# A change to a kernel

A Trainium2 kernel in raw Bass. Each change is traced through the code before it is run; then its result is given, and at the end why.

## The inputs

From the reference program:

~~~python
D_MODEL = 2048
BATCH = 1
SEQ = 256
DEPTH = 1
GRID_W = 64
CTX_LEN = 256
D_MIX = D_MODEL
HEAD_DIM = 128
D_ATTN = D_MIX // 2
N_Q_HEADS = D_ATTN // HEAD_DIM
N_KV_HEADS = 2
Q_PER_KV = N_Q_HEADS // N_KV_HEADS
D_KV = N_KV_HEADS * HEAD_DIM
WINDOW = 128
BLOCK = 128
D_GMLP = D_MIX // 4
N_GMLP_HEADS = D_GMLP // HEAD_DIM
GMLP_CHUNK = 128
D_CONV = D_MIX - D_ATTN - D_GMLP
CONV_WIDTH = 31
Q_END = D_ATTN
K_END = Q_END + D_KV
V_END = K_END + D_KV
G_END = V_END + 2 * D_GMLP
D_IN = G_END + 2 * D_CONV
N_EXPERTS = 16
N_EXPERT_GROUPS = 4
EXPERTS_PER_GROUP = N_EXPERTS // N_EXPERT_GROUPS
TOP_K = 2
D_EXPERT = 1024
ROPE_THETA = 10000.0
EPS = 1e-6
NEG_INF = -1e30
kernel_name = 'hybrid_parallel_heads_dit_block'
_drawn_inputs = setup_inputs
def setup_inputs(seed: int = 0) -> dict:
    key = jax.random.key(seed)
    ks = jax.random.split(key, 26)
    f32 = jnp.float32
    D = D_MODEL
    def nrm(k, shape, s):
        return jax.random.normal(k, shape, f32) * s
    return {
        'x': nrm(ks[0], (BATCH, SEQ, D), 1.0),
        'c': nrm(ks[1], (BATCH, D), 1.0),
        'ctx': nrm(ks[2], (BATCH, CTX_LEN, D), 1.0),
        'c_ctx': nrm(ks[3], (D,), 1.0),
        'w_mod': nrm(ks[4], (DEPTH, D, 6 * D), 0.5 * D ** -0.5),
        'b_mod': nrm(ks[5], (DEPTH, 6 * D), 0.02),
        'norm_mix_g': 1.0 + nrm(ks[6], (DEPTH, D), 0.02),
        'norm_ffn_g': 1.0 + nrm(ks[7], (DEPTH, D), 0.02),
        'w_in': nrm(ks[8], (DEPTH, D, D_IN), D ** -0.5),
        'w_out': nrm(ks[9], (DEPTH, D_MIX, D), D_MIX ** -0.5),
        'q_norm_g': 1.0 + nrm(ks[10], (DEPTH, HEAD_DIM), 0.02),
        'k_norm_g': 1.0 + nrm(ks[11], (DEPTH, HEAD_DIM), 0.02),
        'attn_sink': nrm(ks[12], (DEPTH, N_Q_HEADS), 0.5),
        'gmlp_ln_g': 1.0 + nrm(ks[13], (DEPTH, D_GMLP), 0.02),
        'gmlp_ln_b': nrm(ks[14], (DEPTH, D_GMLP), 0.02),
        'gmlp_w_s': nrm(ks[15], (DEPTH, N_GMLP_HEADS, GMLP_CHUNK, GMLP_CHUNK), GMLP_CHUNK ** -0.5),
        'gmlp_b_s': 1.0 + nrm(ks[16], (DEPTH, N_GMLP_HEADS, GMLP_CHUNK), 0.02),
        'conv_w': nrm(ks[17], (DEPTH, CONV_WIDTH, D_CONV), CONV_WIDTH ** -0.5),
        'conv_b': nrm(ks[18], (DEPTH, D_CONV), 0.02),
        'conv_ln_g': 1.0 + nrm(ks[19], (DEPTH, D_CONV), 0.02),
        'conv_ln_b': nrm(ks[20], (DEPTH, D_CONV), 0.02),
        'w_router': nrm(ks[21], (D, N_EXPERTS), D ** -0.5),
        'router_bias': nrm(ks[22], (N_EXPERTS,), 0.01),
        'w_gate': nrm(ks[23], (DEPTH, N_EXPERTS, D, D_EXPERT), D ** -0.5),
        'w_up': nrm(ks[24], (DEPTH, N_EXPERTS, D, D_EXPERT), D ** -0.5),
        'w_down': nrm(ks[25], (DEPTH, N_EXPERTS, D_EXPERT, D), D_EXPERT ** -0.5),
    }
def setup_inputs(seed=0):
    import zlib
    import numpy as np
    out = dict(_drawn_inputs(seed))
    spreads = {}
    factors = {'norm_mix_g': 5.218,
     'q_norm_g': 24.207,
     'k_norm_g': 25.789,
     'attn_sink': 8.0,
     'gmlp_ln_g': 33.024,
     'gmlp_ln_b': 34.322,
     'gmlp_b_s': 32.171,
     'conv_b': 64.0,
     'conv_ln_g': 200.0,
     'conv_ln_b': 64.0,
     'norm_ffn_g': 8.0,
     'router_bias': 7.804}
    for name, (base, spread) in spreads.items():
        noise = np.random.default_rng([zlib.crc32(name.encode()), seed]).standard_normal(out[name].shape)
        drawn = base * np.exp(spread * noise) if base else spread * noise
        out[name] = __import__('jax').numpy.asarray(drawn.astype(out[name].dtype))
    for name, factor in factors.items():
        out[name] = (out[name] * factor).astype(out[name].dtype)
    return out
~~~

## The kernel

This version passes the check below. Parts that the changes do not touch are left out, as marked.

~~~python
from contextlib import ExitStack
import numpy as np
import concourse.bass as bass
from concourse import mybir
F32 = mybir.dt.float32
I32 = mybir.dt.int32
ALU = mybir.AluOpType
ACT = mybir.ActivationFunctionType
AX = mybir.AxisListType
P = 128
D = 2048
KT = D // P
SEQ = 256
TT = SEQ // P
HD = 128
NH, NKV = 8, 2
GRID_W = 64
CW = 31
PAD = CW // 2
NE, NG, EPG = 16, 4, 4
# ... lines 21 to 23 left out
N = 512
SLOTS = 8
PRE_SLOTS = 6
HALF = D // 2
# ... lines 28 to 39 stand in the diff
def make_schedule():
    seq = [("tok", 0), ("tok", 1)] + [("mod", 0, 0, c) for c in range(4)]
    seq += [("tok", 2), ("tok", 3), ("ext", 0, 0)] + [("mod", 0, 1, c) for c in range(4)] + [("ext", 0, 1)]
    for b in range(4):
# ... lines 44 to 48 left out
    after = {
        (KV_, 3): [("convsum",), ("qT", 0)], (Q1_, 0): [("convsq",), ("half", 0)], (Q1_, 1): [("kT",)], (V_, 2): [("qT", 1)],
    }
    halves = {2: 1, 5: 2}
# ... lines 53 to 69 left out
    gate = [("gate", k) for k in range(KT)]
    after = {(0, 0): [("bcast", 2), ("bcast", 3)], (0, 1): [("gated",), ("half", 3)], (1, 3): [("half", 4)],
             (3, 0): [("half", 5)] + gate[0:2], (3, 1): [("shift",), ("logits", 0)] + gate[2:4],
             (3, 2): [("logits", 1)] + gate[4:6], (3, 3): [("shift_rows",), ("logits", 2)] + gate[6:8]}
    for g in range(4):
        for c in range(4):
            seq.append(("wout", g, c))
# ... lines 77 to 84 stand in the diff
NUMBER = {s: n for n, s in enumerate(CHUNK_STEPS)}
def constants():
    p = np.arange(P)[:, None]
    c = np.arange(P)[None, :]
# ... lines 89 to 91 left out
    col = np.tile(np.arange(GRID_W, dtype=f), rows)
# ... lines 93 to 98 left out
    cand = np.arange(CAND)
    one = np.ones((P, 1))
    t = {
        "ident": p == c,
# ... lines 103 to 109 stand in the diff
        "blk_lo": (np.arange(P)[:, None] // NE) * BLK,
        "expert": np.arange(P)[:, None] % NE,
        "cand_lo": one * ((cand // NE) * BLK)[None],
        "g4": one * (np.arange(NG) - 2 * NG)[None],
# ... lines 114 to 117 left out
    at, cols = {}, 0
    for k, v in t.items():
        at[k] = (cols, v.shape[1])
# ... lines 121 to 125 left out
PARAM_AT, PARAMS = {}, 0
# ... lines 127 to 132 left out
def build(nc, x, ctx, params, consts, b_half, w_mix, w_half, w_gmod, w_in, w_out, w_gate, w_up, w_down, out):
    with ExitStack() as stack:
        def sb(name, shape, dt=F32):
            return stack.enter_context(nc.sbuf_tensor(name, shape, dt))
        def sem(name):
            return stack.enter_context(nc.semaphore(name))
# ... lines 139 to 146 stand in the diff
        silu_c = sb("silu_c", [P, KT, 32])
        modcol = sb("modcol", [P, 5, KT, 2])
        scale_mix = sb("scale_mix", [P, KT, 2])
        scale_ffn = sb("scale_ffn", [P, KT])
# ... lines 151 to 154 left out
        rs_tok = sb("rs_tok", [P, 2 * TT])
        rope = sb("rope", [P, 4, TT, HD])
        work = sb("work", [P, 1024])
        heads = sb("heads", [P, 1024])
        yT = sb("yT", [P, 4, SEQ + 2 * PAD])
        bufA = sb("bufA", [P, 1024])
# ... lines 161 to 170 stand in the diff
            if at >= CONST_COLS:
                return heads[:, at - CONST_COLS:at - CONST_COLS + n]
            return const[:, at:at + n]
        def par(name):
            at, n = PARAM_AT[name]
            return param[:, at:at + n]
        ident, ones = k_("ident"), k_("ones")
        qk_gain = par("qk_gain").rearrange("p (i d) -> p i d", i=2)
        sink, rbias = par("sink"), par("rbias")
        gm_gb = par("gm_gb").rearrange("p (i n) -> p i n", i=2)
        w_sT = par("w_sT").rearrange("p (h q) -> p h q", h=4)
# ... lines 182 to 201 stand in the diff
        probsT = yT_flat[:, 0:4 * SEQ].rearrange("p (k t) -> p k t", k=4)
        cand = yT_flat[:, 0:4 * CAND].rearrange("p (t i c) -> p t i c", t=TT, i=2)
        candT = yT_flat[0:CAND, 256:768].rearrange("c (t i p) -> c t i p", t=TT, i=2)
        job = yT_flat[:, 768:768 + 4 * JOBS].rearrange("p (i t j) -> p i t j", i=2, t=TT)
# ... lines 206 to 208 left out
        gate_b = early[:, 0, :]
# ... lines 210 to 216 left out
        half_slots = ring[:, PRE_SLOTS:SLOTS, :].rearrange("p s (h n) -> p (s h) n", h=2)
        ps = stack.enter_context(nc.psum_tensor("ps", [P, 8, N], F32))
        Z = [ps[:, i, :] for i in range(4)]
# ... lines 220 to 227 stand in the diff
        half_in = [sem(f"half_in{i}") for i in range(HALF_SLOTS)]
        bias_in, half_zero = sem("bias_in"), sem("half_zero")
        half_step, half_done, half_saved = sem("half_step"), sem("half_done"), sem("half_saved")
        shift_done = sem("shift_done")
        gate_done, gate_saved = sem("gate_done"), sem("gate_saved")
        half_scaled = sem("half_scaled")
        half_free = sem("half_free")
        landed = [sem(f"landed{i}") for i in range(SLOTS)]
        slot_free = sem("slot_free")
        zeroed = sem("zeroed")
        silu_done = sem("silu_done")
        sumsq_done, scaled, tokT_done = sem("sumsq_done"), sem("scaled"), sem("tokT_done")
        tokT_act, tokT_dve = sem("tokT_act"), sem("tokT_dve")
        row_done, row_saved, ext_done, modcol_saved = (sem(s) for s in (
            "row_done", "row_saved", "ext_done", "modcol_saved"))
        scale_done, nT_ready, nC_ready = sem("scale_done"), sem("nT_ready"), sem("nC_ready")
        a_saved, g_saved, conv_done = (sem(s) for s in ("a_saved", "g_saved", "conv_done"))
        csum_done, centred, csq_saved, csq_done, cnorm = (sem(s) for s in (
            "csum_done", "centred", "csq_saved", "csq_done", "cnorm"))
        conv_saved = sem("conv_saved")
        sq_saved, qk_read, v_saved, rope_done, headT_done, headT_saved = (sem(s) for s in (
            "sq_saved", "qk_read", "v_saved", "rope_done", "headT_done", "headT_saved"))
        score_done, neg_max, exp_done, den_done, probs_done, pT_done, pT0_saved, pT1_saved, pv_done, pv_saved = (
            sem(s) for s in ("score_done", "neg_max", "exp_done", "den_done", "probs_done", "pT_done",
                             "pT0_saved", "pT1_saved", "pv_done", "pv_saved"))
        gelu_v, v_ready, spatial_done, mixed_saved, gelu_u, gated, gatedT_done, gatedT_saved = (
            sem(s) for s in ("gelu_v", "v_ready", "spatial_done", "mixed_saved", "gelu_u", "gated",
                             "gatedT_done", "gatedT_saved"))
        bcast_done, bcast_saved = sem("bcast_done"), sem("bcast_saved")
        h_ready, hT_done, hT_saved, hsq_done, wr_ready = (sem(s) for s in (
            "h_ready", "hT_done", "hT_saved", "hsq_done", "wr_ready"))
        logit_done, logit_saved, score_saved, rbias_row, mask_ready, pos_done, cand_ready, candT_done = (
            sem(s) for s in ("logit_done", "logit_saved", "score_saved", "rbias_row", "mask_ready",
# ... lines 261 to 278 stand in the diff
        def job_place(i):
            return (i + PRE_SLOTS) % SLOTS
        def slot(n):
# ... lines 282 to 284 left out
        def used(g):
            return used_chunk(NUMBER["win", g, 12])
# ... lines 287 to 291 left out
        def link(ins):
            dve_count[0] += 1
            ins.then_inc(dve_step, 1)
            nc.vector.wait_ge(dve_step, dve_count[0])
        @block.sync
        def _(sp):
            sp.dma_start(param[:, 0:FIRST_PARAMS], params[:, 0:FIRST_PARAMS]).then_inc(par_in, 16)
            sp.dma_start(const[:], consts[:, 0:CONST_COLS]).then_inc(const_in, 16)
            for n, (kind, *at) in enumerate(CHUNK_STEPS):
                sp.wait_ge(slot_free, n + 1)
# ... lines 302 to 306 left out
                elif kind == "wout":
                    src = w_out[at[0] * 4 + at[1]]
                else:
# ... lines 310 to 316 stand in the diff
                    if i == 0:
                        sp.wait_ge(half_step, HALF_SLOTS + 6 * KT)
                    sp.wait_ge(slot_free, j * JCH + used_job(i - SLOTS))
# ... lines 320 to 322 left out
            for q in (0, 1, 3, 2):
                if q == 3:
                    sp.wait_ge(last_part, 2)
                else:
                    sp.wait_ge(out_ready, q + 1)
                t, h = q // 2, q % 2
                sp.dma_start(out[t * P:(t + 1) * P, h * 1024:(h + 1) * 1024],
                             tokens[:, t, h * 1024:(h + 1) * 1024]).then_inc(out_sent, 16)
            sp.wait_ge(out_sent, 64)
        @block.gpsimd
        def _(pool):
# ... lines 334 to 344 left out
            def start_half(i):
                pool.wait_ge(half_free, i + 1)
                pool.memset(halves[:, i % 2, :], 0.0).then_inc(half_zero, 1)
                pool.wait_ge(half_zero, i + 1)
                pool.dma_start(halves[0:1, i % 2, :], b_half[:, i * HALF:(i + 1) * HALF]).then_inc(bias_in, 16)
# ... lines 350 to 354 left out
            pool.memset(small[:, 60:61], 0.0).then_inc(half_free, 2)
            pool.memset(small[:, 59:60], 0.0).then_inc(half_step, HALF_SLOTS)
            for m in range(HALF_SLOTS):
                load_rows(m)
            for m in range(FIRST):
# ... lines 360 to 362 left out
                total = halves[:, 0, :]
                pool.tensor_tensor(total, total, half_slots[:, m % HALF_SLOTS, :], ALU.add).then_inc(half_step, 1)
                pool.wait_ge(half_step, HALF_SLOTS + m + 1)
# ... lines 366 to 377 stand in the diff
            pool.tensor_tensor(y, y, gate_b[:, 1024:2048], ALU.mult).then_inc(last_part, 1)
            pool.wait_ge(last_part, 1)
            pool.tensor_tensor(o, o, y, ALU.add).then_inc(last_part, 1)
        @block.tensor
        def _(pe):
            pe.wait_ge(const_in, 16)
            pe.wait_ge(silu_done, 1)
            for step in SCHEDULE:
                kind = step[0]
# ... lines 387 to 612 left out
                elif kind == "logits":
# ... lines 614 to 621 left out
                    if g == 3:
                        mm.then_inc(logit_done, 1)
                elif kind == "route":
                    part = step[1]
                    if part == 1:
                        pe.wait_ge(mask_ready, 1)
                        mask = rt[:, 15]
                        pe.matmul(T[:, 0:NE], k_("before"), mask[:, 0, :], start=True, stop=True)
                        pe.matmul(T[:, NE:2 * NE], ones, mask[:, 0, :], start=True, stop=False)
                        pe.matmul(T[:, NE:2 * NE], k_("before"), mask[:, 1, :], start=False, stop=True)
# ... lines 632 to 644 stand in the diff
                                mm = pe.transpose(C[0][0:CAND, (2 * t + i) * P:(2 * t + i + 1) * P],
                                                  cand[:, t, i, :], ident)
                        mm.then_inc(candT_done, 1)
                    else:
                        pe.wait_ge(table_oh, 2)
                        for i in range(2):
                            for t in range(TT):
                                at = (i * TT + t) * JOBS
                                pe.matmul(Z[0][:, at:at + JOBS], candT[:, t, i, :], onehot_j[:],
                                          start=True, stop=True)
# ... lines 655 to 668 stand in the diff
                    before = sum(place(n) == at for n in range(NPRE))
                    pe.wait_ge(landed[at], j * (16 * JCH // SLOTS) + 16 * (before + i // SLOTS + 1))
                    return ring[:, at, :]
                pe.wait_ge(xg_ready, j + 1)
                for m, out_b in ((0, Gb), (1, Ub)):
                    if m == 1:
                        pe.wait_ge(bcast_saved, 8)
                    for i in range(8):
# ... lines 677 to 739 stand in the diff
                    experts(j, True)
                with pe.Else():
                    experts(j, False)
        @block.scalar
        def _(act):
            copy = nc.scalar.copy
# ... lines 746 to 785 left out
            def save_half(i):
                act.wait_ge(half_free, i + 3)
                if i < 2:
                    at = 64 * (i % 2)
                    copy(modrow[at:at + 64, 0, :], M[at:at + 64, :]).then_inc(half_saved, 1)
                else:
                    at = 8 * (i % 2)
# ... lines 793 to 799 left out
            def save_qT(g):
                act.wait_ge(headT_done, 3 if g else 1)
                for t in range(TT):
                    last = copy(qT[:, 4 * g:4 * g + 4, t * P:(t + 1) * P], S[t].rearrange("p (h t) -> p h t", h=4))
# ... lines 804 to 818 left out
            for q in range(4):
                last = act.activation(mixT[:, 12 + q, :], acc[:, q, :], ACT.Silu, bias=cv_b[:, q:q + 1],
                                      scale=cv_g[:, q:q + 1])
# ... lines 822 to 858 left out
            for i in range(4):
                act.wait_ge(bcast_done, i + 1)
                copy(gate_b[:, i * N:(i + 1) * N], M).then_inc(bcast_saved, 1)
            act.wait_ge(gatedT_done, 1)
            for t in range(TT):
                last = copy(mixT[:, 8:12, t * P:(t + 1) * P], (C[0] if t else T).rearrange("p (h t) -> p h t", h=4))
            last.then_inc(gatedT_saved, 1)
            save_half(3)
            for g in range(4):
# ... lines 868 to 874 left out
                for t in range(TT):
                    last = copy(hrT[:, 4 * g:4 * g + 4, t * P:(t + 1) * P], (T if t else C[0]).rearrange("p (k t) -> p k t", k=4))
                last.then_inc(hT_saved, 1)
                if g in (0, 2):
# ... lines 879 to 892 stand in the diff
                last.then_inc(silu_saved, 1)
                act.wait_ge(ehT_done, j + 1)
# ... lines 895 to 924 stand in the diff
            def rsqrt(y, v, tmp):
                link(ts(y.bitcast(I32), v.bitcast(I32), 1, None, ALU.logical_shift_right))
                link(ts(y.bitcast(I32), y.bitcast(I32), -1.0, float(0x5F3759DF), ALU.mult, ALU.add))
# ... lines 928 to 932 left out
            def save_tokT(t):
                for q in (0, 2):
                    dve.wait_ge(tokT_done, 4 * t + q + 1)
                    nc.vector.tensor_copy(nT[:, 4 * q:4 * q + 4, t * P:(t + 1) * P],
                                          Z[q].rearrange("p (k t) -> p k t", k=4)).then_inc(tokT_dve, 1)
            def save_modcol(b, p):
                at = slice(4 * b, 4 * b + 4)
                dve.wait_ge(ext_done, 2 * b + p + 1)
                tt(modcol[:, p, at], (T if p else M)[:, 0:8].rearrange("p (k r) -> p k r", r=2),
                   b_mix[:, p, at].unsqueeze(2).broadcast_to([P, 4, 2]), ALU.add).then_inc(modcol_saved, 1)
# ... lines 943 to 968 left out
            for b in range(4):
                at = slice(4 * b, 4 * b + 4)
# ... lines 971 to 999 left out
            def rotate(z, at, n_heads, table, t):
# ... lines 1001 to 1004 left out
                last = tt(o, zh, rope[:, table, t:t + 1, :].broadcast_to([P, n_heads, HD]), ALU.mult)
                for a, b in ((0, 64), (64, 0)):
                    last = tt(w[:, :, a:a + 64], zh[:, :, b:b + 64],
# ... lines 1008 to 1013 left out
            def rotate_q(idx, bank):
                if idx:
                    dve.wait_ge(headT_done, idx)
                for t in range(TT):
                    last = rotate(ps[:, bank + t, :], t * N, 4, 0, t)
# ... lines 1019 to 1064 left out
            for h in range(NH):
# ... lines 1066 to 1073 left out
                for t in range(TT):
                    last = ts(probs[:, t, :], probs[:, t, :], small[:, 4 + t:5 + t], None, ALU.mult)
# ... lines 1076 to 1095 left out
            for t in range(TT):
                last = tt(vbuf[:, t, :].rearrange("p (h d) -> p h d", h=4),
# ... lines 1098 to 1103 left out
            for g in range(4):
# ... lines 1105 to 1116 left out
                for t in range(TT):
                    last = tt(work[:, t * N:(t + 1) * N], ps[:, b + t, :], gate_b[:, g * N:(g + 1) * N], ALU.mult)
# ... lines 1119 to 1148 left out
            def first_max(values, numbers, n, mx, eq, low, hot):
                shape = [P, TT, n]
                link(nc.vector.tensor_reduce(mx, values, AX.X, ALU.max))
                link(tt(eq, values, mx.unsqueeze(2).broadcast_to(shape), ALU.is_equal))
                link(tt(eq, eq, numbers.unsqueeze(1).broadcast_to(shape), ALU.mult))
                link(nc.vector.tensor_reduce(low, eq, AX.X, ALU.min))
                link(tt(hot, numbers.unsqueeze(1).broadcast_to(shape), low.unsqueeze(2).broadcast_to(shape),
                        ALU.is_equal))
# ... lines 1157 to 1160 left out
            masked = rt[:, 10]
            link(ts(geq, ghot, BIG, -BIG, ALU.mult, ALU.add))
            m4 = masked.rearrange("p t (g e) -> p (t g) e", e=EPG)
            link(tt(m4, sel.rearrange("p t (g e) -> p (t g) e", e=EPG),
                    g1(9).unsqueeze(2).broadcast_to([P, 2 * NG, EPG]), ALU.mult))
            link(tt(m4, m4, g1(8).unsqueeze(2).broadcast_to([P, 2 * NG, EPG]), ALU.add))
# ... lines 1167 to 1189 stand in the diff
            for t in range(TT):
                tt(cand[:, t, 0, :].rearrange("p (b e) -> p b e", b=NBLK),
                   rt[:, 16, t:t + 1, :].broadcast_to([P, NBLK, NE]), lows, ALU.subtract)
                last = nc.vector.tensor_copy(cand[:, t, 1, :].rearrange("p (b e) -> p b e", b=NBLK),
# ... lines 1194 to 1214 stand in the diff
            dve.wait_ge(candT_done, 1)
# ... lines 1216 to 1252 stand in the diff
                    hidden_product(j, False)
                for t in range(TT):
                    for h in range(2):
                        dve.wait_ge(scattered, j * 4 + (2 * t + h + 1))
                        y = yacc[:, t, h, :]
                        tt(y, Yb[:, 2 * h:2 * h + 2, :].rearrange("p a n -> p (a n)"), y, ALU.add) \
                            .then_inc(summed, 1)
            dve.wait_ge(summed, jobs * 4 + 4)
            dve.wait_ge(bcast_saved, 8)
            ts(small[:, 33:34], small[:, 63:64], 1.0, None, ALU.mult).then_inc(y_done, 1)
# ... lines 1263 to 1268 left out
def kernel(**inputs):
# ... lines 1270 to 1282 left out
    small = {
# ... lines 1284 to 1312 left out
    for name, v in packed.items():
        v = np.ascontiguousarray(v, dtype=np.float32)
        arrays[name + "_dram"] = v
        args.append(nc.dram_tensor(name + "_dram", v.shape, F32, kind="ExternalInput").ap())
# ... lines 1317 to 1320 left out
~~~

## The check

Each version is built for the chip and then run in the instruction-level simulator with its race detector on. The run must end, and the outputs must be finite and agree with the reference within bounds. A version can fail by a data race, a semaphore race, a deadlock, NaN or inf, wrong values, a read of memory that it has not written, or a refusal by the build. The simulator fills memory that was never written with NaN and refuses most reads of bytes that still belong to an earlier tile.

## Change 1, to the kernel above

~~~diff
--- before.py
+++ after.py
@@ -28,12 +28,11 @@
 FIRST = 14
 HALF_SLOTS = 4
 CH = 2048
-BASE, REST = 64, 32
+BASE, REST = 32, 64
 BLK = BASE + REST
 NBLK = -(-SEQ // BLK)
 CAND = NBLK * NE
 JOBS = NE + (2 * SEQ - NE) // BLK + 1
-EARLY = 2
 JCH = 24
 GROUPS = [("a", 2560), ("g", 3072), ("q0", 0), ("kv", 1024), ("q1", 512), ("v", 2048), ("u", 1536)]
 A_, G_, Q0_, KV_, Q1_, V_, U_ = range(7)
@@ -77,8 +76,13 @@
             if g and c == 0:
                 seq.append(("hT", g - 1))
             seq += after.get((g, c), [])
-    seq += [("hT", 3)] + gate[8:9] + [("logits", 3)] + gate[9:13] + [("route", 1)] + gate[13:14]
-    return seq + [("route", 2)] + gate[14:15] + [("route", 3)] + gate[15:16]
+    seq += [("hT", 3)] + gate[8:9] + [("logits", 3)] + gate[9:13] + [("route", 1)] + gate[13:16]
+    for k in range(KT):
+        seq.append(("gather", k))
+        if k in (0, 2, 5):
+            seq.append(("route", 2 + (0, 2, 5).index(k)))
+        seq += [("gate_b", (k - 8) // 2)] * (k >= 8 and k % 2 == 0)
+    return seq
 SCHEDULE = make_schedule()
 CHUNK_STEPS = [s for s in SCHEDULE if s[0] in ("mod", "wout", "gate") or (s[0] == "win" and s[2] % 4 == 0)]
 NPRE = len(CHUNK_STEPS)
@@ -103,7 +107,10 @@
         "before": p < c,
         "mask0": np.where(c <= p, 0, -BIG),
         "mask1": np.where(c >= p, 0, -BIG),
-        "slots": one * np.arange(BLK)[None],
+        "slots": one * np.arange(2 * SEQ)[None],
+        "slots_a": one * (np.arange(P) % BASE)[None],
+        "slots_b": one * (BASE + np.arange(P) % REST)[None],
+        "before_c": p < (np.arange(CAND) % NE)[None],
         "jobno": one * np.arange(JOBS)[None],
         "sel": (p % 32 == np.arange(2)[None]),
         "spread": (p == 32 * (np.arange(N) // P)[None]),
@@ -139,8 +146,9 @@
         ring = sb("ring", [P, SLOTS, CH])
         const = sb("const", [P, CONST_COLS])
         param = sb("param", [P, PARAMS])
-        tokens = sb("tokens", [P, 2 * TT, D])
-        nT_all = sb("nT_all", [P, KT * 2 * SEQ])
+        big = sb("big", [P, 2 * TT * D + KT * 2 * SEQ + P])
+        tokens = big[:, 0:2 * TT * D].rearrange("p (t d) -> p t d", t=2 * TT)
+        nT_all = big[:, 2 * TT * D:]
         early = sb("early", [P, 2, D])
         halves = sb("halves", [P, 2, HALF])
         modrow = sb("modrow", [P, 2, N])
@@ -161,10 +169,10 @@
         bufB = sb("bufB", [P, 1024])
         probs = sb("probs", [P, 2, N])
         small = sb("small", [P, 64])
-        n_i = sb("n_i", [1, 2 * JOBS + 1], I32)
+        n_i = sb("n_i", [1, 3 * JOBS + 1], I32)
         hsq = sb("hsq", [P, TT, 4])
         onehot_j = sb("onehot_j", [CAND, JOBS])
-        vcol = sb("vcol", [CAND, 8])
+        vcol = sb("vcol", [CAND, 10])
         rrow = sb("rrow", [1, NE])
         def k_(name):
             at, n = CONST_AT[name]
@@ -182,20 +190,23 @@
         conv_cols = par("conv").rearrange("p (q n) -> p q n", q=4)
         wr = par("wr").rearrange("p (k e) -> p k e", k=KT)
         mixT = tokens[:, TT:2 * TT, :].rearrange("p a d -> p (a d)").rearrange("p (k t) -> p k t", k=KT)
-        nT = nT_all[:].rearrange("p (k t) -> p k t", k=KT)
-        yacc = nT_all[:, 0:TT * D].rearrange("p (t h n) -> p t h n", t=TT, h=2)
-        hrT = nT_all[:, TT * D:].rearrange("p (k t) -> p k t", k=KT)
-        tail = TT * D
+        nT = nT_all[:, 0:KT * 2 * SEQ].rearrange("p (k t) -> p k t", k=KT)
+        hrT = nT_all[:, TT * D:2 * TT * D].rearrange("p (k t) -> p k t", k=KT)
+        yacc = nT_all[:, TT * D + P:2 * TT * D + P].rearrange("p (t h n) -> p t h n", t=TT, h=2)
         def part(buf, at, n):
             return buf[:, at:at + n]
-        xg = part(nT_all, tail, KT * BLK).rearrange("p (k s) -> p k s", k=KT)
-        outs = part(nT_all, tail + 1536, D)
-        spread_T = part(nT_all, tail + 3584, 256).rearrange("p (t n) -> p t n", t=TT)
-        hT = [part(bufA, 0, 512), part(nT_all, tail + 3840, 256)]
-        silu_g = [part(work, 0, 512), part(bufA, 512, 256)]
-        hidden = [part(work, 512, 512), part(bufA, 768, 256)]
-        oh_in = part(bufB, 0, TT * BLK).rearrange("p (t s) -> p t s", t=TT)
-        oh_out = part(bufB, 256, TT * BLK).rearrange("p (t s) -> p t s", t=TT)
+        SORTED = TT * D
+        xg_all = big[:, SORTED:SORTED + KT * 2 * SEQ].rearrange("p (k s) -> p k s", k=KT)
+        oh_all = work[:].rearrange("p (t s) -> p t s", t=TT)
+        oh_more = bufB[:].rearrange("p (t s) -> p t s", t=TT)
+        spare, spare2 = early[:, 1, :], halves[:].rearrange("p i n -> p (i n)")
+        xg = part(spare, 0, KT * BLK).rearrange("p (k s) -> p k s", k=KT)
+        spread_T = [part(spare, 1536 + 256 * i, 256).rearrange("p (t n) -> p t n", t=TT) for i in range(2)]
+        outs = [part(spare2, 0, N), part(spare2, N, 2 * N).rearrange("p (h n) -> p h n", h=2)]
+        hT = [part(spare2, 3 * N, 256), part(bufA, 0, 512)]
+        silu_g = [part(bufA, 512, 256), part(work, 0, 512)]
+        hidden = [part(bufA, 768, 256), part(work, 512, 512)]
+        oh_out = [part(bufB, 256 * i, 256).rearrange("p (t s) -> p t s", t=TT) for i in range(2)]
         bc = probs[:].rearrange("p t n -> p (t n)")[:, 0:3 * SEQ].rearrange("p (i t) -> p i t", i=3)
         rt = heads[:, 0:24 * TT * NE].rearrange("p (i t e) -> p i t e", i=24, t=TT)
         yT_flat = yT[:].rearrange("p c t -> p (c t)")
@@ -220,8 +231,8 @@
         S = [ps[:, 4, :], ps[:, 5, :]]
         C = [ps[:, 2, :], ps[:, 3, :]]
         T, M = ps[:, 6, :], ps[:, 7, :]
-        Gb, Ub, Db = [ps[:, 0, :], ps[:, 1, 0:256]], [ps[:, 2, :], ps[:, 3, 0:256]], [ps[:, 0:2, :], ps[:, 2, :]]
-        Xb = Yb = ps[:, 4:8, :]
+        Gb, Ub, Db = [ps[:, 1, 0:256], ps[:, 0, :]], [ps[:, 3, 0:256], ps[:, 2, :]], [ps[:, 2, :], ps[:, 0:2, :]]
+        Yb = ps[:, 4:8, :]
         pair = {A_: 0, G_: 2, Q0_: 4, KV_: 0, Q1_: 4, V_: 0, U_: 4}
         par_in, const_in, tok_in, ctx_in, rest_in, misc_in = (sem(s) for s in (
             "par_in", "const_in", "tok_in", "ctx_in", "rest_in", "misc_in"))
@@ -261,18 +272,12 @@
                              "pos_done", "cand_ready", "candT_done"))
         count_saved, order_done, table_oh, table_done, table_ready, y_zeroed = (sem(s) for s in (
             "count_saved", "order_done", "table_oh", "table_done", "table_ready", "y_zeroed"))
-        oh_ready, gathered, xg_ready, silu_saved, hidden_ready = (sem(s) for s in (
-            "oh_ready", "gathered", "xg_ready", "silu_saved", "hidden_ready"))
+        oh_ready, gathered, sorted_saved, xg_ready, silu_saved, hidden_ready, shift_ready = (sem(s) for s in (
+            "oh_ready", "gathered", "sorted_saved", "xg_ready", "silu_saved", "hidden_ready", "shift_ready"))
         ehT_done, ehT_saved, o_act, o_dve, scattered, summed = (sem(s) for s in (
             "ehT_done", "ehT_saved", "o_act", "o_dve", "scattered", "summed"))
         y_done, last_part, out_ready, out_sent = (sem(s) for s in ("y_done", "last_part", "out_ready", "out_sent"))
         dve_step, spread_saved = sem("dve_step"), sem("spread_saved")
-        def save_outputs(eng, copy, odd, wide):
-            for q in (odd, 2 + odd):
-                if wide:
-                    copy(outs[BASE:BLK, q * N:(q + 1) * N], Db[1][REST * q:REST * (q + 1), :])
-                copy(outs[0:BASE, q * N:(q + 1) * N], Db[0][BASE * (q // 2):BASE * (q // 2 + 1), odd, :]) \
-                    .then_inc(o_dve if odd else o_act, 1)
         block = stack.enter_context(nc.Block())
         def place(n):
             return (n - NPRE) % PRE_SLOTS
@@ -310,7 +315,7 @@
                     src = w_gmod[at[0]]
                 sp.dma_start(slot(n), src).then_inc(landed[place(n)], 16)
             sp.wait_ge(table_ready, 1)
-            jobs = sp.value_load(n_i[0:1, 2 * JOBS:2 * JOBS + 1], min_val=1, max_val=JOBS - 1)
+            jobs = sp.value_load(n_i[0:1, 3 * JOBS:3 * JOBS + 1], min_val=1, max_val=JOBS - 1)
             with sp.Fori(0, jobs) as j:
                 e = sp.value_load(n_i[0:1, bass.ds(j, 1)], min_val=0, max_val=NE - 1)
                 for i in range(JCH):
@@ -366,12 +371,12 @@
                 load_rows(m + HALF_SLOTS)
             for m in range(FIRST + HALF_SLOTS, 5 * KT):
                 load_rows(m)
-            pool.wait_ge(slot_free, used(U_))
-            pool.memset(nT_all[:, 0:TT * D], 0.0).then_inc(y_zeroed, 1)
             for m in range(5 * KT, 6 * KT):
                 load_rows(m)
             for i in (6, 7):
                 start_half(i)
+            pool.wait_ge(logit_done, 1)
+            pool.memset(nT_all[:, TT * D + P:2 * TT * D + P], 0.0).then_inc(y_zeroed, 1)
             pool.wait_ge(y_done, 1)
             pool.wait_ge(bcast_saved, 8)
             y, o = yacc[:, 1, 1, :], tokens[:, 1, 1024:2048]
@@ -632,13 +637,16 @@
                         for t in range(TT):
                             mm = pe.matmul(T[0:CAND, 128:129], cand[:, t, 0, :], ones[:, 0:1],
                                            start=(t == 0), stop=(t == TT - 1))
-                        mm.then_inc(pos_done, 1)
+                        pe.wait_ge(shift_ready, 1)
+                        pe.matmul(T[:, 2 * NE:3 * NE], ones, rt[:, 18, 0, :], start=True, stop=True).then_inc(pos_done, 1)
                     elif part == 2:
                         pe.wait_ge(count_saved, 1)
                         pe.matmul(T[0:CAND, 0:2], k_("before")[0:CAND, 0:CAND], vcol[:, 0:2],
                                   start=True, stop=True)
+                        pe.matmul(T[0:CAND, 4:5], k_("before_c")[0:NE, :], vcol[0:NE, 8:9], start=True, stop=True)
                         pe.matmul(T[0:CAND, 2:4], ones[0:CAND, 0:CAND], vcol[:, 0:2], start=True, stop=True) \
                             .then_inc(order_done, 1)
+                    elif part == 3:
                         pe.wait_ge(cand_ready, 1)
                         for t in range(TT):
                             for i in range(2):
@@ -655,14 +663,27 @@
                         pe.matmul(Z[0][0:1, 256:256 + JOBS], k_("expert")[0:CAND, :], onehot_j[:],
                                   start=True, stop=True)
                         pe.matmul(Z[0][0:1, 256 + JOBS:256 + 2 * JOBS], vcol[:, 1:2], onehot_j[:],
+                                  start=True, stop=True)
+                        pe.matmul(Z[0][0:1, 256 + 2 * JOBS:256 + 3 * JOBS], vcol[:, 9:10], onehot_j[:],
                                   start=True, stop=True).then_inc(table_done, 1)
-            def gather(half):
-                for k in range(8 * half, 8 * half + 8):
+                elif kind == "gather":
+                    k = step[1]
+                    if k == 0:
+                        pe.wait_ge(oh_ready, 1)
+                    elif k > 1:
+                        pe.wait_ge(sorted_saved, k - 1)
                     for t in range(TT):
-                        mm = pe.matmul(Xb[:, k // 4, (k % 4) * BLK:(k % 4 + 1) * BLK],
-                                       tokens[:, t, k * P:(k + 1) * P], oh_in[:, t, :],
+                        mm = pe.matmul(S[k % 2], tokens[:, t, k * P:(k + 1) * P], oh_all[:, t, :],
                                        start=(t == 0), stop=(t == TT - 1))
-                mm.then_inc(gathered, 1)
+                    mm.then_inc(gathered, 1)
+                elif kind == "gate_b":
+                    i = step[1]
+                    if i == 0:
+                        pe.wait_ge(gate_saved, 1)
+                    elif i > 1:
+                        pe.wait_ge(bcast_saved, 3 + i)
+                    pe.matmul(C[i % 2], k_("spread")[:, i * P:(i + 1) * P], modrow[:, 0, :], start=True, stop=True) \
+                        .then_inc(bcast_done, 1)
             def experts(j, wide):
                 def arrived(i):
                     at = job_place(i)
@@ -677,63 +698,54 @@
                         w = arrived(8 * m + i).rearrange("p (k f) -> p k f", k=2)
                         for kk in range(2):
                             k = 2 * i + kk
-                            for f in range(2):
+                            for f in range(4):
                                 mm = pe.matmul(out_b[0][BASE * f:BASE * (f + 1), :], xg[:, k, 0:BASE],
-                                               w[:, kk, f * N:(f + 1) * N], start=(k == 0), stop=(k == KT - 1))
+                                               w[:, kk, f * 256:(f + 1) * 256], start=(k == 0), stop=(k == KT - 1))
                         for kk in range(2 * wide):
                             k = 2 * i + kk
-                            for f in range(4):
+                            for f in range(2):
                                 mm = pe.matmul(out_b[1][REST * f:REST * (f + 1), :], xg[:, k, BASE:BLK],
-                                               w[:, kk, f * 256:(f + 1) * 256], start=(k == 0), stop=(k == KT - 1))
+                                               w[:, kk, f * N:(f + 1) * N], start=(k == 0), stop=(k == KT - 1))
                         mm.then_inc(slot_free, 1)
-                pe.wait_ge(oh_ready, j + 2)
-                pe.wait_ge(summed, j * 4 + 4)
-                gather(0)
                 pe.wait_ge(hidden_ready, j + 1)
                 for i in range(1 + wide):
-                    for q in range(4 // (i + 1)):
+                    for q in range(2 * (i + 1)):
                         pe.transpose(Gb[i][:, q * P:(q + 1) * P], hidden[i][:, q * P:(q + 1) * P], ident)
-                for t in range(TT):
-                    mm = pe.transpose(Ub[0][0:BLK, t * P:(t + 1) * P], oh_out[:, t, :], ident)
+                    for t in range(TT):
+                        mm = pe.transpose(Ub[i][:, t * P:(t + 1) * P], oh_out[i][:, t, :], ident)
                 mm.then_inc(ehT_done, 1)
-                gather(1)
                 pe.wait_ge(ehT_saved, j + 1)
                 pe.wait_ge(spread_saved, j + 1)
                 for i in range(8):
                     w = arrived(16 + i)
-                    for q in (0, 2, 1, 3):
-                        mm = pe.matmul(Db[0][BASE * (q // 2):BASE * (q // 2 + 1), q % 2, :],
-                                       hT[0][:, (i % 4) * P + BASE * (i // 4):(i % 4) * P + BASE * (i // 4 + 1)],
+                    for q in range(4):
+                        mm = pe.matmul(Db[0][BASE * q:BASE * (q + 1), :],
+                                       hT[0][:, (i % 2) * P + BASE * (i // 2):(i % 2) * P + BASE * (i // 2 + 1)],
                                        w[:, q * N:(q + 1) * N], start=(i == 0), stop=(i == 7))
-                    for q in range(4 * wide):
-                        mm = pe.matmul(Db[1][REST * q:REST * (q + 1), :],
-                                       hT[1][:, (i % 2) * P + REST * (i // 2):(i % 2) * P + REST * (i // 2 + 1)],
+                    for q in (0, 2, 1, 3) if wide else ():
+                        mm = pe.matmul(Db[1][REST * (q // 2):REST * (q // 2 + 1), q % 2, :],
+                                       hT[1][:, (i % 4) * P + REST * (i // 4):(i % 4) * P + REST * (i // 4 + 1)],
                                        w[:, q * N:(q + 1) * N], start=(i == 0), stop=(i == 7))
                     mm.then_inc(slot_free, 1)
-                pe.wait_ge(xg_ready, j + 2)
-                rows_used = BLK if wide else BASE
+                pe.wait_ge(o_act, j + 1)
+                pe.wait_ge(summed, j * 4 + 4)
                 for t in range(TT):
                     for q in range(4):
-                        if t == 0:
-                            pe.wait_ge(o_dve if q % 2 else o_act, j * 2 + (q // 2 + 1))
-                        elif q % 2 == 0:
+                        if t == 1 and q % 2 == 0:
                             pe.wait_ge(summed, j * 4 + (5 + q // 2))
-                        mm = pe.matmul(Yb[:, q, :], spread_T[0:rows_used, t, :],
-                                       outs[0:rows_used, q * N:(q + 1) * N], start=True, stop=True)
+                        mm = pe.matmul(Yb[:, q, :], spread_T[0][BASE * q:BASE * (q + 1), t, :],
+                                       outs[0][BASE * q:BASE * (q + 1), :], start=True, stop=not wide)
+                        if not wide and q % 2:
+                            mm.then_inc(scattered, 1)
+                    if wide and t == 0:
+                        pe.wait_ge(o_dve, j + 1)
+                    for q in (0, 2, 1, 3) if wide else ():
+                        mm = pe.matmul(Yb[:, q, :], spread_T[1][REST * (q // 2):REST * (q // 2 + 1), t, :],
+                                       outs[1][REST * (q // 2):REST * (q // 2 + 1), q % 2, :], start=False, stop=True)
                         if q % 2:
                             mm.then_inc(scattered, 1)
             pe.wait_ge(table_ready, 1)
-            jobs = pe.value_load(n_i[0:1, 2 * JOBS:2 * JOBS + 1], min_val=1, max_val=JOBS - 1)
-            pe.wait_ge(oh_ready, 1)
-            gather(0)
-            gather(1)
-            for i in range(4):
-                if i == 0:
-                    pe.wait_ge(gate_saved, 1)
-                elif i > 1:
-                    pe.wait_ge(bcast_saved, 3 + i)
-                pe.matmul(C[i % 2], k_("spread")[:, i * P:(i + 1) * P], modrow[:, 0, :], start=True, stop=True) \
-                    .then_inc(bcast_done, 1)
+            jobs = pe.value_load(n_i[0:1, 3 * JOBS:3 * JOBS + 1], min_val=1, max_val=JOBS - 1)
             with pe.Fori(0, jobs) as j:
                 wide = pe.value_load(n_i[0:1, bass.ds(j + JOBS, 1)], min_val=0, max_val=1)
                 with pe.If(wide):
@@ -879,14 +891,22 @@
                     save_half(4 + g // 2)
             act.wait_ge(logit_saved, 1)
             act.activation(rt[:, 1], rt[:, 0], ACT.Sigmoid).then_inc(score_saved, 1)
+            act.wait_ge(gate_done, 1)
+            copy(modrow[:, 0, :], C[1]).then_inc(gate_saved, 1)
+            for k in range(KT):
+                act.wait_ge(gathered, k + 1)
+                act.activation(xg_all[:, k, :], S[k % 2], ACT.Identity, bias=modcol[:, 3, k, 0:1],
+                               scale=scale_ffn[:, k:k + 1]).then_inc(sorted_saved, 1)
+                if k >= 9 and k % 2:
+                    i = (k - 9) // 2
+                    act.wait_ge(bcast_done, 5 + i)
+                    copy(gate_b[:, i * N:(i + 1) * N], C[i % 2]).then_inc(bcast_saved, 1)
             act.wait_ge(table_ready, 1)
-            jobs = act.value_load(n_i[0:1, 2 * JOBS:2 * JOBS + 1], min_val=1, max_val=JOBS - 1)
-            def save_tokens(half):
-                for k in range(8 * half, 8 * half + 8):
-                    last = act.activation(xg[:, k, :], Xb[:, k // 4, (k % 4) * BLK:(k % 4 + 1) * BLK], ACT.Identity,
-                                          bias=modcol[:, 3, k, 0:1], scale=scale_ffn[:, k:k + 1])
-                return last
-            def job_evac(j, wide):
+            jobs = act.value_load(n_i[0:1, 3 * JOBS:3 * JOBS + 1], min_val=1, max_val=JOBS - 1)
+            def job_rows(at):
+                span = big[:, bass.ds(at + SORTED, KT * 2 * SEQ)].rearrange("p (k s) -> p k s", k=KT)
+                return copy(xg, span[:, :, 0:BLK]).then_inc(xg_ready, 1)
+            def job_evac(j, wide, at):
                 act.wait_ge(slot_free, j * JCH + used_job(7))
                 for i in range(1 + wide):
                     last = act.activation(silu_g[i], Gb[i], ACT.Silu)
@@ -895,30 +915,19 @@
                 for i in range(1 + wide):
                     last = copy(hT[i], Gb[i])
                 last.then_inc(ehT_saved, 1)
-                act.wait_ge(gathered, j * 2 + 3)
-                save_tokens(0)
-                act.wait_ge(gathered, j * 2 + 4)
-                save_tokens(1).then_inc(xg_ready, 1)
+                job_rows(at)
                 act.wait_ge(slot_free, j * JCH + used_job(23))
-                save_outputs(act, copy, 0, wide)
-            act.wait_ge(gate_done, 1)
-            copy(modrow[:, 0, :], C[1]).then_inc(gate_saved, 1)
-            act.wait_ge(gathered, 2)
-            save_tokens(0)
-            def save_gate(i):
-                act.wait_ge(bcast_done, 5 + i)
-                copy(gate_b[:, i * N:(i + 1) * N], C[i % 2]).then_inc(bcast_saved, 1)
-            save_gate(0)
-            save_gate(1)
-            save_tokens(1).then_inc(xg_ready, 1)
-            save_gate(2)
-            save_gate(3)
+                copy(outs[0], Db[0]).then_inc(o_act, 1)
+            at = act.value_load(n_i[0:1, 2 * JOBS:2 * JOBS + 1], min_val=0, max_val=2 * SEQ - 1)
+            act.wait_ge(sorted_saved, KT)
+            job_rows(at)
             with act.Fori(0, jobs) as j:
                 wide = act.value_load(n_i[0:1, bass.ds(j + JOBS, 1)], min_val=0, max_val=1)
+                at = act.value_load(n_i[0:1, bass.ds(j + 2 * JOBS + 1, 1)], min_val=0, max_val=2 * SEQ - 1)
                 with act.If(wide):
-                    job_evac(j, True)
+                    job_evac(j, True, at)
                 with act.Else():
-                    job_evac(j, False)
+                    job_evac(j, False, at)
         @block.vector
         def _(dve):
             tt, ts, stt = nc.vector.tensor_tensor, nc.vector.tensor_scalar, nc.vector.scalar_tensor_tensor
@@ -1167,23 +1176,41 @@
             first_max(masked, k_("e16"), NE, small[:, 0:2], rt[:, 11], small[:, 2:4], rt[:, 12])
             link(ts(rt[:, 11], rt[:, 12], -3 * BIG, None, ALU.mult))
             link(tt(masked, masked, rt[:, 11], ALU.add))
-            first_max(masked, k_("e16"), NE, small[:, 0:2], rt[:, 11], small[:, 2:4], rt[:, 13])
+            first_max(masked, k_("e16"), NE, small[:, 0:2], rt[:, 11], small[:, 4:6], rt[:, 13])
             mask, gates = rt[:, 15], rt[:, 14]
             link(tt(mask, rt[:, 12], rt[:, 13], ALU.add))
             for t in range(TT):
                 last = nc.vector.tensor_copy(cand[:, t, 0, :].rearrange("p (b e) -> p b e", b=NBLK),
                                              rt[:, 15, t:t + 1, :].broadcast_to([P, NBLK, NE]))
             last.then_inc(mask_ready, 1)
+            for i, n in ((2, 16), (4, 17)):
+                last = tt(rt[:, n], k_("e16").unsqueeze(1).broadcast_to([P, TT, NE]),
+                          small[:, i:i + 2].unsqueeze(2).broadcast_to([P, TT, NE]), ALU.is_gt)
+            link(last)
+            link(tt(rt[:, 16], rt[:, 16], rt[:, 17], ALU.add))
+            tt(rt[:, 18, 0, :], rt[:, 16, 0, :], rt[:, 16, 1, :], ALU.add).then_inc(shift_ready, 1)
+            dve.wait_ge(pos_done, 1)
+            pos = rt[:, 16]
+            link(nc.vector.tensor_copy(rt[:, 19], T[:, 0:2 * NE].rearrange("p (t e) -> p t e", t=TT)))
+            link(tt(rt[:, 17], rt[:, 19], T[:, 2 * NE:3 * NE].unsqueeze(1).broadcast_to([P, TT, NE]), ALU.add))
+            both = rt[:, 20:22]
+            link(tt(both, rt[:, 12:14], rt[:, 17:18].broadcast_to([P, 2, TT, NE]), ALU.mult))
+            place4 = small[:, 6:10].rearrange("p (i t) -> p i t", i=2)
+            link(nc.vector.tensor_reduce(place4, both, AX.X, ALU.add))
+            for t in range(TT):
+                ts(oh_all[:, t, :], k_("slots"), place4[:, 0, t:t + 1], rs_tok[:, t:t + 1], ALU.is_equal, ALU.mult)
+                last = ts(oh_more[:, t, :], k_("slots"), place4[:, 1, t:t + 1], rs_tok[:, t:t + 1],
+                          ALU.is_equal, ALU.mult)
+            link(last)
+            tt(oh_all, oh_all, oh_more, ALU.add).then_inc(oh_ready, 1)
+            link(nc.vector.tensor_copy(vcol[:, 8:9], T[0:CAND, 128:129]))
+            link(ts(vcol[:, 1:2], vcol[:, 8:9], k_("blk_lo")[0:CAND, :], float(BASE), ALU.subtract, ALU.is_gt))
+            ts(vcol[:, 0:1], vcol[:, 8:9], k_("blk_lo")[0:CAND, :], None, ALU.is_gt).then_inc(count_saved, 1)
             link(tt(gates, scores, mask, ALU.mult))
             link(nc.vector.tensor_reduce(small[:, 0:2], gates, AX.X, ALU.add))
             link(nc.vector.reciprocal(small[:, 2:4], small[:, 0:2]))
             link(tt(gates, gates, small[:, 2:4].unsqueeze(2).broadcast_to([P, TT, NE]), ALU.mult))
-            dve.wait_ge(pos_done, 1)
-            pos = rt[:, 16]
-            link(ts(pos, T[:, 0:2 * NE].rearrange("p (t e) -> p t e", t=TT), 1.0, None, ALU.add))
-            link(ts(vcol[:, 1:2], T[0:CAND, 128:129], k_("blk_lo")[0:CAND, :], float(BASE),
-                    ALU.subtract, ALU.is_gt))
-            ts(vcol[:, 0:1], T[0:CAND, 128:129], k_("blk_lo")[0:CAND, :], None, ALU.is_gt).then_inc(count_saved, 1)
+            link(ts(pos, rt[:, 19], 1.0, None, ALU.add))
             link(tt(pos, pos, mask, ALU.mult))
             link(ts(pos, pos, -1.0, None, ALU.add))
             lows = k_("cand_lo").rearrange("p (b e) -> p b e", b=NBLK)
@@ -1194,21 +1221,17 @@
                                              rt[:, 14, t:t + 1, :].broadcast_to([P, NBLK, NE]))
             last.then_inc(cand_ready, 1)
             dve.wait_ge(order_done, 1)
-            col = [vcol[:, i:i + 1] for i in range(8)]
+            col = [vcol[:, i:i + 1] for i in range(8)] + [vcol[:, 9:10]]
+            tt(col[8], T[0:CAND, 4:5], k_("blk_lo")[0:CAND, :], ALU.add)
             link(nc.vector.tensor_copy(vcol[:, 2:6], T[0:CAND, 0:4]))
             tt(col[6], col[2], col[3], ALU.subtract)
             link(tt(col[7], col[4], col[5], ALU.subtract))
-            ts(col[2], col[3], 2.0, float(EARLY), ALU.mult, ALU.add)
-            link(ts(col[4], col[6], 2.0 - EARLY, 0.0, ALU.add, ALU.max))
-            tt(col[2], col[2], col[7], ALU.min)
-            link(ts(col[4], col[4], 0.5, -0.25, ALU.mult, ALU.add))
-            tt(col[2], col[2], col[3], ALU.add)
-            link(ts(col[4], col[4], 2.0 ** 23, None, ALU.add))
-            link(ts(col[4], col[4], 2.0 ** 23, col[5], ALU.subtract, ALU.min))
-            link(tt(col[6], col[6], col[4], ALU.add))
-            link(tt(col[7], col[2], col[6], ALU.subtract))
-            link(ts(col[2], col[7], col[1], col[6], ALU.mult, ALU.add))
-            link(nc.vector.tensor_copy(n_i[:, 2 * JOBS:2 * JOBS + 1], T[0:1, 2:3]))
+            ts(col[2], col[3], 1.0, col[7], ALU.add, ALU.min)
+            link(ts(col[4], col[6], col[5], col[6], ALU.min, ALU.add))
+            link(tt(col[2], col[2], col[3], ALU.add))
+            link(tt(col[7], col[2], col[4], ALU.subtract))
+            link(ts(col[2], col[7], col[1], col[4], ALU.mult, ALU.add))
+            link(nc.vector.tensor_copy(n_i[:, 3 * JOBS:3 * JOBS + 1], T[0:1, 2:3]))
             dve.wait_ge(count_saved, 1)
             ts(onehot_j[:], k_("jobno")[0:CAND, :], col[2], col[0], ALU.is_equal, ALU.mult) \
                 .then_inc(table_oh, 1)
@@ -1216,37 +1239,35 @@
             nc.vector.tensor_copy(candT.rearrange("c t i p -> c (t i p)"), C[0][0:CAND, :]).then_inc(table_oh, 1)
             dve.wait_ge(table_done, 1)
             link(nc.vector.tensor_copy(job.rearrange("p i t j -> p (i t j)"), Z[0][:, 0:4 * JOBS]))
-            nc.vector.tensor_copy(n_i[:, 0:2 * JOBS], Z[0][0:1, 256:256 + 2 * JOBS]).then_inc(table_ready, 1)
+            nc.vector.tensor_copy(n_i[:, 0:3 * JOBS], Z[0][0:1, 256:256 + 3 * JOBS]).then_inc(table_ready, 1)
             dve.wait_ge(table_ready, 1)
-            def gather_matrix(j):
+            def spread_matrix(j, i):
                 for t in range(TT):
-                    last = ts(oh_in[:, t, :], k_("slots"), job[:, 0, t, bass.ds(j, 1)], rs_tok[:, t:t + 1],
-                              ALU.is_equal, ALU.mult)
-                last.then_inc(oh_ready, 1)
-            def spread_matrix(j):
-                for t in range(TT):
-                    last = ts(oh_out[:, t, :], k_("slots"), job[:, 0, t, bass.ds(j, 1)],
+                    last = ts(oh_out[i][:, t, :], k_("slots_b" if i else "slots_a"), job[:, 0, t, bass.ds(j, 1)],
                               job[:, 1, t, bass.ds(j, 1)], ALU.is_equal, ALU.mult)
                 return last
             def hidden_product(j, wide):
+                for i in range(1 + wide):
+                    spread_matrix(j, i)
                 dve.wait_ge(silu_saved, j + 1)
                 dve.wait_ge(slot_free, j * JCH + used_job(15))
                 for i in range(1 + wide):
                     last = tt(hidden[i], silu_g[i], Ub[i], ALU.mult)
                 last.then_inc(hidden_ready, 1)
                 dve.wait_ge(ehT_done, j + 1)
-                nc.vector.tensor_copy(spread_T[0:BLK].rearrange("p t n -> p (t n)"), Ub[0][0:BLK, 0:SEQ]) \
-                    .then_inc(spread_saved, 1)
+                for i in range(1 + wide):
+                    last = nc.vector.tensor_copy(spread_T[i].rearrange("p t n -> p (t n)"), Ub[i][:, 0:SEQ])
+                last.then_inc(spread_saved, 1)
                 dve.wait_ge(slot_free, j * JCH + used_job(23))
-                save_outputs(dve, nc.vector.tensor_copy, 1, wide)
-            jobs = dve.value_load(n_i[0:1, 2 * JOBS:2 * JOBS + 1], min_val=1, max_val=JOBS - 1)
-            gather_matrix(0)
+                if wide:
+                    nc.vector.tensor_copy(outs[1], Db[1]).then_inc(o_dve, 1)
+                else:
+                    ts(small[:, 34:35], small[:, 63:64], 1.0, None, ALU.mult).then_inc(o_dve, 1)
+            jobs = dve.value_load(n_i[0:1, 3 * JOBS:3 * JOBS + 1], min_val=1, max_val=JOBS - 1)
+            dve.wait_ge(gathered, KT)
             dve.wait_ge(y_zeroed, 1)
             with dve.Fori(0, jobs) as j:
                 wide = dve.value_load(n_i[0:1, bass.ds(j + JOBS, 1)], min_val=0, max_val=1)
-                dve.wait_ge(gathered, j * 2 + 2)
-                gather_matrix(j + 1)
-                spread_matrix(j)
                 with dve.If(wide):
                     hidden_product(j, True)
                 with dve.Else():
~~~

### Trace

1. Hunks in order.
- Constants: `BASE, REST = 32, 64`; `EARLY` goes. BLK stays 96, NBLK 3, CAND 48, JOBS 16+496//96+1 = 22.
- Schedule: gate 13..15 move earlier; `gather` 0..15 with routes 2, 3, 4 after k = 0, 2, 5; `gate_b` 0..3 after k = 8, 10, 12, 14.
- Constants table: `slots` 512 wide, plus `slots_a`, `slots_b`, `before_c`.
- Buffers: `big` joins tokens and nT_all plus 128 columns; n_i [1,67], vcol [48,10]; xg_all, yacc, oh_all, xg, spread_T, outs, hT and others are re-placed.
- PSUM: Gb, Ub, Db swap narrow and wide parts; Xb goes.
- Semaphores: `sorted_saved`, `shift_ready` added; `save_outputs` removed.
- SP: job count at n_i[66]. Pool: yacc zeroed after `logit_done`.
- PE: routing base matmuls, gather steps, gate_b steps, job body. ACT: sorted save, `job_rows`. DVE: places, order, spread matrices.

2. Buffers. `big` has 8192+8192+128 = 16512 columns. xg_all is 4096..12287: mixT, then the first half of nT_all. The first ACT write waits `gathered` 1, which PE signals after all wout matmuls and after `oh_ready`, so mixT and nT are finished with. hrT is big 12288..16383; yacc is 12416..16511. Can zeroing yacc hit a live hrT? `pool.wait_ge(logit_done, 1)` comes from the g == 3 logits on PE, whose matmuls complete in program order as the Trainium skill's TensorE page states, so earlier logits are done too. Closed.

3. Dynamic read. `big[:, bass.ds(at + SORTED, KT * 2 * SEQ)]` with `at` at most 511 ends at 12798, inside 16512. The elements taken in the last row end at 4096+511+15*512+95 = 12382. That is 95 columns past xg_all, in the hrT remnant 12288..12415, which ACT wrote, and it stops before yacc at 12416. Surplus slots hold finite values and match no job position. Closed.

4. Scratch. spare holds xg 0..1535 and spread_T 1536..2047. spare2 holds outs 0..511 and 512..1535, then hT[0] 1536..1791. bufA holds hT[1] 0..511, silu_g[0] 512..767, hidden[0] 768..1023. oh_out takes 0..511 of bufB, whose oh_more is dead once `dve.wait_ge(gathered, KT)` passes. work carries oh_all, then silu_g[1] and hidden[1] after the last gather. The lines that used early[:, 1, :] are left out, as are the PE reads of halves 6 and 7. Writes to halves begin only after `ehT_done`, later on PE than every gate step.

5. SBUF space. Growth is 512 bytes in big, about 720*4 = 2880 in the constants, and 96 in n_i and vcol: about 3.5 KB. Lines 151 to 154 and the parameter widths are left out, so no total can be formed. A residual risk.

6. Places. The second choice's number is kept in small[:, 4:6]; the first's remains in 2:4 until the gates overwrite it, which is after use. rt[:, 16]+rt[:, 17] counts choices with a smaller expert number. PE waits `shift_ready` and sums rt[:, 18, 0] through ones into T[:, 32:48]. DVE signals it before waiting `pos_done`, so there is no cycle. rt[:, 19]+T gives a unique position 0..511 for each of 512 choices. oh_all therefore has one nonzero per column, and every xg_all column is filled.

7. T bank. Could a `start` clear an open sum? T[:, 16:32] opens and closes back to back, then T[0:48, 128], then T[:, 32:48]; groups never interleave, and a clear touches bits only, by the skill's PSUM page. DVE reads T after `pos_done`; route 2 writes T after `count_saved`, behind linked reads of all three parts. `before_c[0:NE]` against vcol[0:16, 8:9] sums the counts of smaller experts, since block 0 candidate p is expert p. Correct.

8. Job order. Wide job w goes to w+min(w+1, N); narrow n goes to n+min(n, W). N=3, W=2: narrow 0, 2, 4 and wide 1, 3. N=1, W=3: narrow 0, wide 1, 2, 3. A permutation. col[6] is unlinked but precedes a linked col[7] on DVE's in-order queue, and its reader follows that link. vcol[9] has a writer before `table_oh`. `at` for job j+1 sits at n_i[j+45]; with at most 21 jobs the last index is 65, below the count at 66. A missing job yields 0.

9. Gather handshakes. k = 0 waits `oh_ready`; k = 2 overwrites bank 4 after `sorted_saved` 1; k = 15 after 14. ACT at k = 9 also waits `bcast_done` 5, issued on PE after gather 8. gate_b 2 at k = 12 waits `bcast_saved` 5, from ACT k = 9. gather 13 waits 12 saves, needing ACT k = 11 and `bcast_done` 6, issued at k = 10. No cycle. Route 3 reaches `cand_ready` without a DVE wait on later gathers. C[0] passes from candT to gate_b 0 after `table_oh` 2; C[1] after `gate_saved`.

10. Job PSUM. Gate and up use banks 1, 3 narrow and 0, 2 wide. Transposes reuse them after `hidden_ready`, by which ACT and DVE have read them. Down writes bank 2 (old Ub[1], read before `spread_saved`) and banks 0, 1 (read before `ehT_saved`). ACT then reads bank 2 while DVE reads 0 and 1: different banks. The next job's bank 2 follows `o_act`; banks 0 and 1 follow `o_dve` in a wide job and were untouched by Db in a narrow one. A narrow job still increments `o_dve`, so j+1 stays right.

11. Indices. Narrow hidden is row 32f+s, column c of 256; the transpose puts row block i = 2f+q at column q*128+32f, which is `(i % 2) * P + BASE * (i // 2)`. Wide gives i = 4f+q and `(i % 4) * P + REST * (i // 4)`. `slots_a` repeats 0..31 four times, so each 32-row group of spread_T[0] matches outs[0]; `slots_b` repeats 32..95 twice for outs[1].

12. Row tiles. Scatter uses K = 32 at partitions 0, 32, 64, 96 into banks 4..7, positions the TensorE page allows. In a wide job, bank 5 first takes rows 32..63, then 0..63. Do different row tiles collide in a bank? Each pair overlaps in rows: q = 0 and 1 lie in 0..63, q = 2 and 3 in 64..127. They share row groups and cannot be disjoint concurrent tiles. `scattered` rises at q = 1 and q = 3, when banks 4,5 and then 6,7 are complete. For t = 1 the `summed` waits 5 and 6 protect those pairs.

13. Reuse across jobs. xg for j+1 is copied after `ehT_done` j+1, behind all gate and up matmuls. oh_out is rewritten after DVE passed the previous `ehT_done`; outs after down work that follows the previous scatter on PE. PE still frees 24 slots per job, matching JCH = 24.

14. Weighing. No printed line gives a cycle, overlap, stale read or wrong index. Space and hidden users of early, bufB and halves remain unseen. The riskiest new access is the sliding read of `big`, closed by yacc starting 128 columns after xg_all. The forecast is a pass.

Verdict before the run: it passes the check (chance of passing: 77 in 100).

### Result

The version passed the check. It also gave the right result on a Trainium2 chip.

## Why change 1 passed

A near version deadlocked:

~~~text
DeadlockException: Deadlock detected!
simulate(): machine quiescent with 43 timeline(s) still parked — deadlock:
  core 0 I-2121: parked on SemWait { wait: SyncWait { sync_type: semaphore, id: 199, ant_name: Some("sorted_saved"), wait_mode: sem_ge_imm, wait_value: Some(1), wait_reg: None }, receive_overhead_ns: 29 }
  core 0 I-240: parked on SemWait { wait: SyncWait { sync_type: semaphore, id: 195, ant_name: Some("table_ready"), wait_mode: sem_ge_imm, wait_value: Some(1), wait_reg: None }, receive_overhead_ns: 0 }
[cut]
~~~

From that version to this one:

~~~diff
--- before.py
+++ after.py
@@ -892,5 +892,4 @@
             act.wait_ge(logit_saved, 1)
             act.activation(rt[:, 1], rt[:, 0], ACT.Sigmoid).then_inc(score_saved, 1)
-            act.wait_ge(table_ready, 1)
             act.wait_ge(gate_done, 1)
             copy(modrow[:, 0, :], C[1]).then_inc(gate_saved, 1)
~~~

The easiest place to break is the handshake between PE's gather steps and ACT's saves. In `SCHEDULE`, routes 3 and 4 stand behind gathers 2 and 5. Gather 2 executes `pe.wait_ge(sorted_saved, k - 1)`, that is, 1. Only ACT's loop increments `sorted_saved`, and in this version that loop stands above `act.wait_ge(table_ready, 1)`. ACT therefore saves as `gathered` rises, PE reaches route 4, `table_done` rises, and DVE signals `table_ready`.

The near version has one extra line: the same wait directly after the Sigmoid, above the loop. ACT then waits for `table_ready`; DVE gives it after `table_done`; PE gives that in route 4, behind gather 2, which waits for ACT's first save. The message fits this: I-2121 is parked on `sorted_saved` at 1, a wait that only gather 2 on PE makes, and I-240 on `table_ready` at 1. The message does not name the engines, and SP, PE and DVE hold `table_ready` waits too.

The rule comes from the code and the message: an engine must not wait for a signal that depends on its own later increment. The removed wait guarded nothing before the job count; the remaining one still precedes ACT's `value_load` calls.

The trace in hindsight. The forecast was right. Step 9 decided it by testing the gather and save handshakes, but it never placed ACT's `table_ready` wait after the save loop, the one order the near version breaks.

Step 9 is false in "gather 13 waits 12 saves, needing ACT k = 11 and `bcast_done` 6". The twelfth save is issued at k = 11 before that iteration's `bcast_done` wait, so it needs only `bcast_done` 5, taken at k = 9. The conclusion of no cycle stands.

Step 1 is false in "gate 13..15 move earlier": gate 13 follows route 1 directly in both versions, and only gates 14 and 15 move.

Steps 4 and 5 left doubts on omitted lines: earlier users of scratch, and the space total. The build settles space; the check and the correct chip result show no harm from the scratch reuse in those runs.

To carry over. When gather work is interleaved with routing steps on PE, follow each evacuating engine's waits in program order and confirm that none above its save loop depends on a routing step queued behind a gather needing those saves.
